# A change to a kernel

A Trainium2 kernel in raw Bass. Each change is traced through the code before it is run; then its result is given, and at the end why.

## The inputs

From the reference program:

~~~python
D_MODEL = 2048
BATCH = 1
SEQ = 512
DEPTH = 1
CHUNK = 64
Q_BLOCK = 128
N_MIXERS = 3
N_HEADS = 4
HEAD_DIM = 256
ATTN_WIDTH = N_HEADS * HEAD_DIM
DIFF_QK_DIM = HEAD_DIM // 2
D_FF = -(-8 * D_MODEL // (3 * 256)) * 256
RMS_EPS = 1e-6
DIFF_EPS = 1e-5
ALIBI_MAX_EXP = 8.0
HI = lax.Precision.HIGHEST
kernel_name = "chunk_causal_hybrid_fox_stickbreak_diffattn"
_drawn_inputs = setup_inputs
def setup_inputs(seed: int = 0) -> dict:
    key = jax.random.key(seed)
    keys = jax.random.split(key, 20)
    D, H, A = D_MODEL, N_HEADS, ATTN_WIDTH
    n_fox = len(range(0, DEPTH, N_MIXERS))
    n_sb = len(range(1, DEPTH, N_MIXERS))
    n_diff = len(range(2, DEPTH, N_MIXERS))
    def nrm(i, shape, scale):
        return jax.random.normal(keys[i], shape, jnp.float32) * scale
    return {
        "x": nrm(0, (BATCH, SEQ, D), 1.0),
        "norm_mix": 1.0 + nrm(1, (DEPTH, D), 0.02),
        "fox_w_in": nrm(2, (n_fox, D, 3 * A + H), D ** -0.5),
        "fox_b_f": 2.0 + nrm(3, (n_fox, H), 0.5),
        "fox_w_out": nrm(4, (n_fox, A, D), A ** -0.5),
        "sb_w_in": nrm(5, (n_sb, D, 3 * A), D ** -0.5),
        "sb_w_out": nrm(6, (n_sb, A, D), A ** -0.5),
        "diff_w_in": nrm(7, (n_diff, D, 3 * A), D ** -0.5),
        "diff_lambda_q1": nrm(8, (n_diff, DIFF_QK_DIM), 0.1),
        "diff_lambda_k1": nrm(9, (n_diff, DIFF_QK_DIM), 0.1),
        "diff_lambda_q2": nrm(10, (n_diff, DIFF_QK_DIM), 0.1),
        "diff_lambda_k2": nrm(11, (n_diff, DIFF_QK_DIM), 0.1),
        "diff_subln": 1.0 + nrm(12, (n_diff, HEAD_DIM), 0.02),
        "diff_w_out": nrm(13, (n_diff, A, D), A ** -0.5),
        "norm_ffn": 1.0 + nrm(14, (DEPTH, D), 0.02),
        "ffn_w_gate_up": nrm(15, (DEPTH, D, 2 * D_FF), D ** -0.5),
        "ffn_w_down": nrm(16, (DEPTH, D_FF, D), D_FF ** -0.5),
        "final_norm": 1.0 + nrm(17, (D,), 0.02),
    }
def setup_inputs(seed=0):
    import zlib
    import numpy as np
    out = dict(_drawn_inputs(seed))
    spreads = {}
    factors = {'norm_mix': 4.331, 'norm_ffn': 4.0, 'final_norm': 2.822}
    for name, (base, spread) in spreads.items():
        noise = np.random.default_rng([zlib.crc32(name.encode()), seed]).standard_normal(out[name].shape)
        drawn = base * np.exp(spread * noise) if base else spread * noise
        out[name] = __import__('jax').numpy.asarray(drawn.astype(out[name].dtype))
    for name, factor in factors.items():
        out[name] = (out[name] * factor).astype(out[name].dtype)
    return out
~~~

## The kernel

This version passes the check below. Parts that the changes do not touch are left out, as marked.

~~~python
from contextlib import ExitStack
import concourse.bass as bass
from concourse import mybir
F32 = mybir.dt.float32
F32R = mybir.dt.float32r
ALU = mybir.AluOpType
ACT = mybir.ActivationFunctionType
AX = mybir.AxisListType.X
P = 128
SLAB = 2048
RAW = 3
RING = 2
BANK = 512
# ... lines 14 to 18 left out
class At:
    def __init__(self, off, per=0, i=0):
        assert per % (RAW * RING) == 0
        self.off, self.per, self.i = off, per, i
        self.raw, self.ring = off % RAW, off % RING
    def count(self, more=0):
        return self.per * self.i + (self.off + more)
    def landed(self):
        return (16 * (self.per // RAW)) * self.i + 16 * (self.off // RAW + 1)
    def plus(self, j):
        return At(self.off + j, self.per, self.i)
# ... lines 30 to 62 stand in the diff
         ("B11", 1): (2, 1), ("B12", 1): (3, 1), ("B22", 1): (4, 2), ("B21", 1): (5, 2),
         ("B11", 2): (0, 2), ("B12", 2): (1, 2), ("B22", 2): (4, 3), ("B21", 2): (5, 3),
         ("B11", 3): (2, 2), ("B12", 3): (3, 2), ("B22", 3): (4, 4), ("B21", 3): (5, 4),
         ("down", 0): (1, 3), ("down", 1): (0, 3), ("down", 2): (4, 5), ("down", 3): (3, 3),
         ("down", 4): (5, 5), ("down", 5): (2, 3), ("down", 6): (4, 6), ("down", 7): (3, 4)}
SLOT_LOADS_0 = (2, 2, 3, 4, 5, 4)
SLOT_LOADS = (3, 3, 3, 4, 6, 5)
def fox_layer(nc, x, norm_mix, w_in, b_f, w_out, norm_ffn, w_gu, w_down, norm_out, out):
    _, S, D = x.shape
# ... lines 72 to 75 left out
    NT, ND = S // P, D // P
    NH = HD // P
    NK = A // P
    NC = D // BANK
    OWN = (3, 2)
    G = 4
# ... lines 82 to 84 left out
    FIRST_WO = PER_HEAD * H
    FIRST_FFN = FIRST_WO + 2 * NC
# ... lines 87 to 100 left out
    with ExitStack() as ctx:
        def sb(name, shape, dt=F32):
            return ctx.enter_context(nc.sbuf_tensor(name, shape, dt))
        def sem(name):
            return ctx.enter_context(nc.semaphore(name))
        def f32(ap):
            return ap.bitcast(F32)
# ... lines 108 to 110 left out
        split = [sb(f"split_{n}", [P, RING, SLAB], F32R) for n in ("hi", "lo")]
        raw = sb("raw", [P, RAW, SLAB])
        oT = [sb(f"oT_{n}", [P, NK, S], F32R) for n in ("hi", "lo")]
        with ExitStack() as later:
            def over(name, cols, dt=F32):
                return later.enter_context(nc.sbuf_tensor(name, [P, cols], dt))
            xres_flat = over("xres", NT * D)
            s3 = [over(f"s3_{n}", 4 * S, F32R) for n in ("hi", "lo")]
            qq = over("qq", 2 * HALF)
            cc = over("cc", S)
            ga = over("ga", S)
# ... lines 122 to 124 left out
        with ExitStack() as later:
            over("under_sy", NT * D + 3 * S)
            sy = over("sy", S)
            over("under_sz", 3 * S)
            sz = over("sz", S)
# ... lines 130 to 156 left out
        ps = ctx.enter_context(nc.psum_tensor("ps", [P, 8, BANK], F32))
        PROJ = (0, 1)
        PVB = (2, 3)
        GATE = PVB[0]
        SC = (4, 5, 6, 7)
        YB = ((0, 1, 7, 4), (2, 3, 5, 6))
        GU = ((2, 3), (0, 1))
        def flat(t):
            return t[:, :, :].rearrange("p a b -> p (a b)")
        h_ffn = [flat(t).rearrange("p (h k t) -> p h k t", k=ND, t=HALF) for t in hT]
        def quarter(part, h, second):
            return flat(hT[part])[:, (2 * h + second) * SLAB:(2 * h + second + 1) * SLAB]
        aT = [quarter(part, 1, 0).rearrange("p (f s) -> p f s", s=S) for part in range(2)]
        A11, A12, A22, S1, S2, S3, S4 = (
            [quarter(part, 0, 0) for part in range(2)], [quarter(part, 0, 1) for part in range(2)],
            [quarter(part, 1, 1) for part in range(2)],
            [flat(oT[part])[:, 0:SLAB] for part in range(2)], [flat(oT[part])[:, SLAB:2 * SLAB] for part in range(2)],
# ... lines 174 to 185 stand in the diff
            return counted(G0_PRODUCTS, G_PRODUCTS, r, more)
        def highs(r, more):
            return counted(G0_HIGHS, G_HIGHS, r, more)
        def y_before(r):
            return NT * NC if r is None else NT * NC * r + 2 * NT * NC
        def n_unit_parts(r):
            return G0_HIGHS if r is None else G_HIGHS
        def place(r, name, i):
            return (LOADS_0 if r is None else LOADS)[name, i]
        def wait_loaded(eng, r, name, i):
            n, nth_load = place(r, name, i)
# ... lines 197 to 203 stand in the diff
        bf_in = sem("bf_in")
        raw_in = [sem(f"raw_in{i}") for i in range(RAW)]
        part_in = [sem(f"part_in{i}") for i in range(6)]
        out_done = sem("out_done")
        hi_ready = sem("hi_ready")
        lo_ready = sem("lo_ready")
# ... lines 210 to 250 left out
        t_hi = sem("t_hi")
        t_lo = sem("t_lo")
        highs_read = sem("highs_read")
        product = sem("product")
        s_sum = sem("s_sum")
        s_hi = sem("s_hi")
        s_lo = sem("s_lo")
# ... lines 258 to 261 left out
        silu_done = sem("silu_done")
        a_done = sem("a_done")
        a_hi = sem("a_hi")
        a_ready = sem("a_ready")
# ... lines 266 to 282 left out
        def nth(cb, tb, last=True):
# ... lines 284 to 298 left out
        def turned(norm, tb, q):
            if norm == 0 and tb == 1:
                return (PROJ + PVB)[q], 0
            before = tb - 1 if norm or tb != 2 else 0
# ... lines 303 to 307 left out
        def wait_used(eng, at):
            n = at.off
            if n < FIRST_WO:
                eng.wait_ge(slab_used, at.per * at.i + (n + 1))
            elif n < FIRST_FFN:
                cb, second = divmod(n - FIRST_WO, 2)
                if second:
                    eng.wait_ge(y_done, NT * (cb + 1))
                else:
                    eng.wait_ge(slab_used, FIRST_WO + cb + 1)
            else:
                eng.wait_ge(slab_used, FIRST_WO + NC + (n - FIRST_FFN) + 1)
# ... lines 320 to 325 left out
        def _(sp):
            def load(at, view, source, first=False):
                if not first:
                    sp.wait_ge(lo_ready, at.count(1 - RAW))
                sp.dma_start(view, source).then_inc(raw_in[at.raw], 16)
# ... lines 331 to 339 left out
            for tb in range(NT):
                sp.dma_start(xres[:, tb, :], x_v[:, tb, :]).then_inc(x_in[tb], 16)
# ... lines 342 to 344 left out
                if tb == 1:
                    with nc.allow_non_contiguous_dma(reason="the gate's four columns"):
                        sp.dma_start(wf[:], w_in_v[:, :, 3 * A:3 * A + H]).then_inc(wf_in, 16)
            sp.dma_start(bf_all[:], b_f.rearrange("a h -> (a h)").partition_broadcast(P)).then_inc(bf_in, 16)
# ... lines 349 to 355 left out
            for j in range(2):
                load(At(FIRST_FFN + j), tile_of(At(FIRST_FFN + j), P), w_gu_v[:, :, j * F:j * F + P])
            def load_part(r, name, i):
                n, _ = place(r, name, i)
                if name == "down":
                    cb, second = divmod(i, 2)
                    k = 2 * second if r is None else G * r + (G + 2 * second)
# ... lines 363 to 370 stand in the diff
                    source = w_gu_v[:, QK8 * second:QK8 * second + QK8, bass.ds(col, P)]
                    view = slot(n).rearrange("p (k n) -> p k n", n=P)
                sp.dma_start(view, source).then_inc(part_in[n], 16)
# ... lines 374 to 391 stand in the diff
                        sp.wait_ge(t_lo, parts(r, n - 8))
                        load_part(r, name, u)
                for at in every[:-1]:
                    u, end = at.u, at.u == G - 2
                    sp.wait_ge(t_sum, at.sums(3))
                    load_part(r, "B22", u + 1)
                    if not (end and is_last(r)):
                        sp.wait_ge(t_lo, at.part(4))
                        load_part(r, *(("down", 0) if end else ("B12", u + 2)))
                    sp.wait_ge(t_sum, at.sums(4))
                    load_part(r, "B21", u + 1)
                    sp.wait_ge(t_lo, at.part(6))
# ... lines 404 to 407 left out
            def load_group(r):
                load_units(r)
                at = units(r)[-1]
                sp.wait_ge(t_sum, at.sums(3))
                load_part(r, "down", 2)
                sp.wait_ge(t_lo, at.part(4))
                load_part(r, "down", 3)
                sp.wait_ge(t_sum, at.sums(4))
                load_part(r, "down", 4)
                sp.wait_ge(t_lo, at.part(6))
                load_part(r, "down", 5)
                for i in (6, 7):
                    sp.wait_ge(t_lo, parts(r, n_unit_parts(r) + i - 3))
# ... lines 421 to 432 left out
            sp.wait_ge(t_sum, at.sums(4))
            load_last(1)
            sp.wait_ge(t_lo, at.part(6))
            load_last(2)
            sp.wait_ge(lo_ready, LAST + 1)
            load_last(3)
            for tb in range(NT):
                for q, ready, count in ((1, out_act, 1), (3, out_dve, 1), (0, out_dve, 2), (2, out_act, 2)):
                    sp.wait_ge(ready, 2 * tb + count)
                    sp.dma_start(out_v[:, tb, q * BANK:(q + 1) * BANK], y(tb, q)).then_inc(out_done, 16)
            sp.wait_ge(out_done, 16 * NT * NC)
        @block.gpsimd
        def _(pool):
# ... lines 446 to 460 left out
            def step(ins):
                nonlocal steps
                steps += 1
                ins.then_inc(var_step, 1)
                pool.wait_ge(var_step, steps)
# ... lines 466 to 504 left out
        def _(act):
# ... lines 506 to 615 left out
            for cb in range(NC):
                act.dma_start(xres[:, :, cb * BANK:(cb + 1) * BANK],
                              x_v[:, :, cb * BANK:(cb + 1) * BANK]).then_inc(x_in[cb], 16)
# ... lines 619 to 642 left out
            take_hT(1, NT - 1)
            def finish(tb):
                act.wait_ge(rstd_ready, NT * 2 + tb + 1)
                for cb in (1, 2):
                    act.wait_ge(weighted, weighed(cb, tb))
                    nc.scalar.activation(y(tb, cb), y(tb, cb), ACT.Copy,
# ... lines 649 to 654 stand in the diff
                        act.wait_ge(product, products_done(r, n_unit_parts(r) + (n - n_unit_parts(r)) // 2))
                    else:
                        act.wait_ge(y_done, y_before(r) + NT * ((n - n_unit_parts(r)) // 2))
                elif r is None:
                    wait_used(act, At(FIRST_FFN))
                elif n == 0:
# ... lines 661 to 667 stand in the diff
            def sum_hi(at, e):
                act.wait_ge(t_sum, at.sums((0, 1, 2, 0, 3, 0, 4)[e]))
                part_hi(at.r, at.first + e, slot(place(at.r, "B12" if e == 4 else "B11", at.u)[0]))
            def down_hi(r, i):
                plain_hi(r, n_unit_parts(r) + i, "down", i)
# ... lines 673 to 686 stand in the diff
            def unit(at, before, then):
                if before:
                    gate_two(before)
# ... lines 690 to 696 stand in the diff
                plain_hi(at.r, at.first + 5, "B21", at.u)
                sum_hi(at, 6)
                if then:
                    plain_hi(at.r, then.first, "B11", then.u)
                elif is_last(at.r):
                    last_hi(0)
# ... lines 703 to 724 left out
            def last_hi(cb):
                act.wait_ge(raw_in[LAST_RAW[cb]], LAST_LANDED[cb])
                at = units(GROUPS - 2)[-1]
                if cb < 2:
                    act.wait_ge(product, at.product((3, 6)[cb]))
                else:
                    act.wait_ge(y_done, y_before(at.r) + NT * (cb - 1))
                nc.scalar.activation(split[0][:, LAST_RING[cb], :], raw[:, LAST_RAW[cb], :],
                                     ACT.Copy).then_inc(hi_ready, 1)
            def sum_piece(i):
                c = slice(i * S, (i + 1) * S)
                act.wait_ge(s_sum, 6 * i + 3)
                nc.scalar.activation(S1[0][:, c], sy[:], ACT.Copy).then_inc(s_hi, 1)
                act.wait_ge(s_sum, 6 * i + 5)
                nc.scalar.activation(S2[0][:, c], sy[:], ACT.Copy).then_inc(s_hi, 1)
                act.wait_ge(s_sum, 6 * i + 6)
                act.wait_ge(s_lo, 3 * i + 2)
                nc.scalar.activation(S3[0][:, c], qq[:], ACT.Copy).then_inc(s_hi, 1)
            def fourth_piece(i):
# ... lines 744 to 769 stand in the diff
            with act.Fori(0, GROUPS - 2) as r:
                group(r, r + 1)
            all_units(GROUPS - 2)
            at = units(GROUPS - 2)[-1]
            gate_two(at)
            last_hi(1)
            act_hi(at.r, at.u, ga[:])
# ... lines 777 to 785 left out
        def _(dve):
            def split_lo(at):
                dve.wait_ge(hi_ready, at.count(1))
                nc.vector.tensor_tensor(split[1][:, at.ring, :], raw[:, at.raw, :],
                                        f32(split[0][:, at.ring, :]), ALU.subtract).then_inc(lo_ready, 1)
            def take_hT(norm, tb):
                for q in range(4):
                    n = 4 * NT * norm + 4 * tb + q
                    dve.wait_ge(hT_hi, n + 1)
                    nc.vector.tensor_tensor(turned_to(1, norm, tb, q),
                                            ps[:, turned(norm, tb, q)[0], :].rearrange("p (c t) -> p c t", t=P),
                                            f32(turned_to(0, norm, tb, q)),
                                            ALU.subtract).then_inc(hT_done, 1)
            def normalise(norm, tb):
# ... lines 800 to 802 left out
                for q in range(OWN[norm]):
                    if tb:
                        dve.wait_ge(h_turned, 4 * NT * norm + 4 * tb + q - 3)
                    nc.vector.scalar_tensor_tensor(tmp[:, q, :], y(tb, q),
                                                   rstd[:, tb:tb + 1], gain[:, q * BANK:(q + 1) * BANK],
                                                   ALU.mult, ALU.mult).then_inc(h_ready, 1)
            def softmax(h):
# ... lines 810 to 816 left out
                for tb in range(NT):
# ... lines 818 to 820 left out
                    nc.vector.tensor_scalar(tmp_row(tb), tmp_row(tb), rinv[:, tb:tb + 1], None,
                                            ALU.mult).then_inc(p_ready, 1)
# ... lines 823 to 924 left out
            def add(count, cb, bank, tb):
                dve.wait_ge(y_done, count)
                part = y(tb, cb)
                nc.vector.tensor_tensor(part, ps[:, bank, :], part, ALU.add).then_inc(added, 1)
# ... lines 929 to 950 left out
            def finish(tb):
                dve.wait_ge(rstd_ready, NT * 2 + tb + 1)
                dve.wait_ge(gain_in, 16 * 3)
                nc.vector.scalar_tensor_tensor(y(tb, NC - 1), y(tb, NC - 1), rstd[:, tb:tb + 1],
                                               gain_out[:, (NC - 1) * BANK:NC * BANK],
                                               ALU.mult, ALU.mult).then_inc(out_dve, 1)
                dve.wait_ge(weighted, tb + 1)
                nc.vector.tensor_scalar(y(tb, 0), y(tb, 0), rstd[:, tb:tb + 1], None,
                                        ALU.mult).then_inc(out_dve, 1)
            def part_lo(r, n, source):
                dve.wait_ge(t_hi, parts(r, n + 1))
                if n >= 2:
                    if n - 2 < n_unit_parts(r):
                        dve.wait_ge(product, products_done(r, n - 1))
                    elif n % 2 == 0:
                        dve.wait_ge(product, products_done(r, n_unit_parts(r) + (n - n_unit_parts(r)) // 2))
                    else:
                        dve.wait_ge(y_done, y_before(r) + NT * ((n - n_unit_parts(r)) // 2))
                elif r is None:
                    wait_used(dve, At(FIRST_FFN))
                elif n == 0:
# ... lines 972 to 978 stand in the diff
                named_lo(at.r, at.first + e, ("B11", "B11", "B11", "B22", "B12", "B21", "B11")[e], at.u)
            def down_lo(r, i):
                named_lo(r, n_unit_parts(r) + i, "down", i)
            def sum_of(at, into, other):
                x1, x2 = (slot(place(at.r, name, at.u)[0]) for name in (into, other))
                nc.vector.tensor_tensor(x1, x1, x2, ALU.add).then_inc(t_sum, 1)
            def first_sum(at):
                dve.wait_ge(t_lo, at.part(0))
                wait_loaded(dve, at.r, "B12", at.u)
                sum_of(at, "B11", "B12")
            def second_sum(at):
                dve.wait_ge(t_lo, at.part(1))
                wait_loaded(dve, at.r, "B22", at.u)
                sum_of(at, "B11", "B22")
# ... lines 993 to 1002 stand in the diff
                                        ALU.subtract).then_inc(a_ready, 1)
            def unit(at, before, then):
                unit_lo(at, 1)
# ... lines 1006 to 1019 stand in the diff
                dve.wait_ge(product, at.product(2))
                dve.wait_ge(a_done, counted(4, 4, at.r, at.u))
                nc.vector.tensor_tensor(cc[:, 0:HALF], qq[:, HALF:2 * HALF], bank(at, 0),
                                        ALU.subtract).then_inc(combined, 1)
                unit_lo(at, 4)
                dve.wait_ge(product, at.product(3))
                dve.wait_ge(combined, at.combined(1))
                nc.vector.tensor_tensor(cc[:, 0:HALF], bank(at, 2), cc[:, 0:HALF], ALU.add).then_inc(combined, 1)
                unit_lo(at, 5)
                dve.wait_ge(t_lo, at.part(2))
                sum_of(at, "B11", "B21")
                dve.wait_ge(product, at.product(4))
                nc.vector.tensor_tensor(cc[:, HALF:S], qq[:, HALF:2 * HALF], bank(at, 0),
                                        ALU.subtract).then_inc(combined, 1)
                unit_lo(at, 6)
                dve.wait_ge(product, at.product(5))
                dve.wait_ge(a_ready, counted(4, 4, at.r, at.u))
                nc.vector.tensor_tensor(ga[:, 0:HALF], bank(at, 3), qq[:, 0:HALF], ALU.add).then_inc(combined, 1)
# ... lines 1038 to 1066 left out
            def last_lo(cb):
                dve.wait_ge(hi_ready, LAST + cb + 1)
                nc.vector.tensor_tensor(split[1][:, LAST_RING[cb], :], raw[:, LAST_RAW[cb], :],
                                        f32(split[0][:, LAST_RING[cb], :]), ALU.subtract).then_inc(lo_ready, 1)
            def step(out, in0, in1, op):
                nc.vector.tensor_tensor(out, in0, in1, op).then_inc(s_sum, 1)
            def low(out, source, hi, count):
                dve.wait_ge(s_hi, count)
                nc.vector.tensor_tensor(out, source, hi, ALU.subtract).then_inc(s_lo, 1)
            def sum_piece(i):
                c = slice(i * S, (i + 1) * S)
                if i:
                    dve.wait_ge(s_lo, 3 * i - 1)
                step(sy[:], f32(A22[0][:, c]), f32(A22[1][:, c]), ALU.add)
                if i:
                    third_low(i - 1)
                    dve.wait_ge(s_lo, 3 * i)
                step(qq[:], f32(A21[0][:, c]), f32(A21[1][:, c]), ALU.add)
                dve.wait_ge(s_sum, 6 * i + 2)
                step(sy[:], qq[:], sy[:], ALU.subtract)
                step(sz[:], f32(A11[0][:, c]), f32(A11[1][:, c]), ALU.add)
                low(S1[1][:, c], sy[:], f32(S1[0][:, c]), 3 * i + 1)
                dve.wait_ge(s_sum, 6 * i + 4)
                dve.wait_ge(s_lo, 3 * i + 1)
                step(sy[:], sy[:], sz[:], ALU.subtract)
                step(qq[:], sz[:], qq[:], ALU.subtract)
                low(S2[1][:, c], sy[:], f32(S2[0][:, c]), 3 * i + 2)
            def third_low(i):
                c = slice(i * S, (i + 1) * S)
# ... lines 1096 to 1129 stand in the diff
            all_units(GROUPS - 2)
            at = units(GROUPS - 2)[-1]
            act_out(at.r, at.u, at.silu(2))
            last_lo(1)
            act_lo(at.r, at.u, ga[:])
            for cb, tb in LAST_DOWN:
# ... lines 1136 to 1140 left out
        def _(pe):
            def products(bank, stationary, moving, tiles, first=True, last=True):
                for t in tiles:
                    for sp, mp in PASSES:
                        ins = nc.tensor.matmul(bank, stationary(sp, t), moving(mp, t),
# ... lines 1146 to 1148 left out
            def turn(norm, tb):
                for q in range(4):
# ... lines 1151 to 1154 left out
                    for c in range(4):
                        ins = nc.tensor.transpose(ps[:, bank, c * P:(c + 1) * P],
                                                  tmp[:, q, c * P:(c + 1) * P], ident[:])
                    ins.then_inc(h_turned, 1)
            ALL = slice(0, S)
            EARLY, LATE = slice(0, S // 2), slice(S // 2, S)
            def project(at, bank, tokens=ALL, tiles=range(ND)):
                pe.wait_ge(lo_ready, at.count(1))
# ... lines 1163 to 1175 left out
            def turn_v(h):
                pe.wait_ge(v_taken, VV * h + VV)
                for b in range(2):
                    for tb in (2 * b, 2 * b + 1):
                        for d in range(NH):
                            col = (tb % 2) * HD + d * P
                            ins = nc.tensor.transpose(ps[:, PVB[b], col:col + P], vT[:, d, tb * P:(tb + 1) * P],
                                                      ident[:])
                    ins.then_inc(vt_done, 1)
            def turn_p(h):
                pe.wait_ge(p_ready, NT * h + NT)
                for b in range(PT_BANKS):
                    for s in (s for s in pt_at if pt_at[s][0] == b):
                        for tb in range(s, NT):
                            col = pt_at[s][1] + (tb - s) * P
                            ins = nc.tensor.transpose(ps[:, SC[b], col:col + P],
                                                      tmp_row(tb)[:, s * P:(s + 1) * P], ident[:])
                    ins.then_inc(pt_done, 1)
            def weigh_v(h):
                pe.wait_ge(v_ready, 2 * h + 2)
                for n, s in enumerate(pt_at):
                    b, col = pt_at[s]
                    pe.wait_ge(pt_ready, PT_BANKS * h + (b + 1))
                    for d in range(NH):
                        ins = products(ps[:, PVB[d], s * P:S], lambda part, k: v[part][:, k, d * P:(d + 1) * P],
# ... lines 1201 to 1220 left out
            def stay_warm(n):
                for _ in range(n):
                    ins = nc.tensor.matmul(ps[:, PROJ[0], :], warm[:, 0:P], warm, start=True, stop=True)
                ins.then_inc(warmed, 1)
            padded = [pad(0), pad(1)]
            def gate(tokens, tiles):
# ... lines 1227 to 1248 left out
            project(first.plus(1), PROJ[1]).then_inc(slab_used, 1)
# ... lines 1250 to 1261 left out
            pe.wait_ge(lo_ready, wo.count(2))
# ... lines 1263 to 1273 left out
            for tb in range(NT):
                ins = mix(0, tb, late, last=True)
                ins.then_inc(y_done, 1)
            def half(cb, part, tb):
                pe.wait_ge(lo_ready, wo.plus(2 * cb + part).count(1))
                if part == 0 and cb >= 2:
                    pe.wait_ge(sq_done, NT + NT * (cb - 2) + tb + 1)
                ins = mix(cb, tb, range(4 * part, 4 * part + 4), first=part == 0, last=part == 1)
                if part == 1:
                    ins.then_inc(y_done, 1)
                elif tb == NT - 1:
                    ins.then_inc(slab_used, 1)
# ... lines 1286 to 1294 left out
                    turn(1, 1)
            turn(1, 2)
            def early(at, bank, h, tiles=range(ND)):
                pe.wait_ge(lo_ready, at.count(1))
                return products(ps[:, bank, h * HALF:(h + 1) * HALF], lambda part, k: slab(split, at, part, k, P),
                                lambda part, k: h_ffn[part][:, h, k, :], tiles, first=tiles[0] == 0,
# ... lines 1301 to 1345 stand in the diff
                half_product(at, 1)
# ... lines 1347 to 1353 stand in the diff
                half_product(at, 3)
# ... lines 1355 to 1361 stand in the diff
                pe.wait_ge(combined, at.combined(3))
                half_product(at, 6)
            def bank_free(r, cb, tb, last=False):
                before = nth(cb - 1, tb, last) if cb else nth(NC - 1, tb, last=False) - NT * NC
                pe.wait_ge(added, y_before(r) + before)
# ... lines 1367 to 1373 stand in the diff
                    unit(at)
                for cb in range(NC):
                    for second in range(2):
                        pe.wait_ge(t_lo, parts(r, n_unit_parts(r) + 2 * cb + second + 1))
                        if cb == 0:
                            pe.wait_ge(a_ready, counted(4, 4, r, 2 * second + 2))
                        for tb in range(NT):
                            if second == 0:
                                bank_free(r, cb, tb)
                            ins = down(r, cb, second, tb)
                            if second:
                                ins.then_inc(y_done, 1)
                        if second == 0:
                            ins.then_inc(product, 1)
            at = At(FIRST_FFN)
            pe.wait_ge(hT_done, 4 * NT + 4 * (NT // 2))
            early(at, GU[0][0], 0)
            early(at.plus(1), GU[0][1], 0, range(0, ND // 2))
            turn(1, 3)
            early(at.plus(1), GU[0][1], 0, range(ND // 2, ND))
# ... lines 1394 to 1401 stand in the diff
            r = GROUPS - 2
            for at in units(r):
                unit(at)
            def last_down(cb, tb, tiles, start=True, stop=True):
                return products(ps[:, down_bank(cb, tb, True), :],
                                lambda part, k: aT[part][:, k, tb * P:(tb + 1) * P],
                                lambda part, k: split[part][:, LAST_RING[cb], k * BANK:(k + 1) * BANK],
                                tiles, first=start, last=stop)
            pe.wait_ge(a_ready, counted(4, 4, r, G - 1))
            pe.wait_ge(lo_ready, LAST + 1)
# ... lines 1412 to 1414 left out
            pe.wait_ge(a_ready, counted(4, 4, r, G))
            for tb in range(2):
                last_down(0, tb, [G - 1], start=False).then_inc(y_done, 1)
            for cb, tb in LAST_DOWN[2:]:
                pe.wait_ge(lo_ready, LAST + cb + 1)
                if cb < NC - 1:
                    bank_free(r, cb, tb, last=True)
                last_down(cb, tb, range(G)).then_inc(y_done, 1)
# ... lines 1423 to 1439 left out
~~~

## The check

Each version is built for the chip and then run in the instruction-level simulator with its race detector on. The run must end, and the outputs must be finite and agree with the reference within bounds. A version can fail by a data race, a semaphore race, a deadlock, NaN or inf, wrong values, a read of memory that it has not written, or a refusal by the build. The simulator fills memory that was never written with NaN and refuses most reads of bytes that still belong to an earlier tile. The race detector takes semaphore waits and drains, with what follows from them, as order. Queue order serves between TensorE's matmuls and transposes, except in the row-tile case below; on another engine it does not order a compute instruction's write after an earlier compute instruction's read, whatever the distance. It also counts as data races, when nothing orders them, two engines on one PSUM bank and 32-partition quadrant, reads included; two matmuls from different row tiles of one tiling mode into one bank and quadrant; and two Pool instructions in which different Q7 cores both read or both write the same 16 partitions, the cores being counted from each operand's start partition. A wait on an engine's compute instruction covers its earlier compute instructions. Most reads of SBUF or PSUM bytes last written under another tensor's name are refused, padding included.

## Change 1, to the kernel above

~~~diff
--- before.py
+++ after.py
@@ -30,33 +30,34 @@
 HALF = 256
 QK8 = 8
 PART = 1024
-G0_PARTS, G_PARTS = 26, 36
-G0_PRODUCTS, G_PRODUCTS = 22, 32
-G0_HIGHS, G_HIGHS = 18, 28
+PLAIN = 3
+G0_PARTS, G_PARTS = 23, 36
+G0_PRODUCTS, G_PRODUCTS = 19, 32
+G0_HIGHS, G_HIGHS = 15, 28
 def counted(first, per, r, more):
     return more if r is None else per * r + (first + more)
 class Unit:
     def __init__(self, r, u):
         self.r, self.u = r, u
-        self.nth = u - 2 if r is None else u
-        self.first = 4 + 7 * self.nth if r is None else 7 * u
+        self.nth = u - PLAIN if r is None else u
+        self.first = 8 + 7 * self.nth if r is None else 7 * u
     def part(self, e):
         return counted(G0_PARTS, G_PARTS, self.r, self.first + e + 1)
     def product(self, e):
         return counted(G0_PRODUCTS, G_PRODUCTS, self.r, self.first + e + 1)
     def sums(self, j):
-        return counted(8, 16, self.r, 4 * self.nth + j)
+        return counted(4, 16, self.r, 4 * self.nth + j)
     def combined(self, j):
-        return counted(8, 16, self.r, 4 * self.nth + j)
+        return counted(4, 16, self.r, 4 * self.nth + j)
     def copied(self, j):
-        return counted(4, 8, self.r, 2 * self.nth + j)
+        return counted(2, 8, self.r, 2 * self.nth + j)
     def silu(self, j):
-        return 2 + 2 * self.nth + j if self.r is None else 8 * self.r + (6 + 2 * self.nth + j)
+        return PLAIN + 2 * self.nth + j if self.r is None else 8 * self.r + (PLAIN + 2 + 2 * self.nth + j)
     def act(self):
         return counted(4, 4, self.r, self.u + 1)
-LOADS_0 = {("B11", 2): (0, 1), ("B12", 2): (1, 1), ("B22", 2): (4, 2), ("B21", 2): (5, 2),
+LOADS_0 = {("plain", 0): (2, 1), ("plain", 1): (3, 1), ("plain", 2): (4, 1), ("plain", 3): (5, 1),
+           ("plain", 4): (0, 1), ("plain", 5): (1, 1), ("plain", 6): (4, 2), ("plain", 7): (5, 2),
            ("B11", 3): (2, 2), ("B12", 3): (3, 2), ("B22", 3): (4, 3), ("B21", 3): (5, 3),
-           ("gate", 0): (2, 1), ("gate", 1): (3, 1), ("up", 0): (4, 1), ("up", 1): (5, 1),
            ("down", 0): (1, 2), ("down", 1): (0, 2), ("down", 2): (4, 4), ("down", 3): (3, 3),
            ("down", 4): (5, 4), ("down", 5): (2, 3), ("down", 6): (4, 5), ("down", 7): (3, 4)}
 LOADS = {("B11", 0): (0, 1), ("B12", 0): (1, 1), ("B22", 0): (4, 1), ("B21", 0): (5, 1),
@@ -174,12 +175,13 @@
             [s3[part][:, :] for part in range(2)], [split[part][:, 1, :] for part in range(2)])
         A21 = [quarter(part, 1, 0) for part in range(2)]
         SEVEN = ((A11, 0), (S1, 1), (S2, 0), (S4, 2), (S3, 0), (A12, 3), (A22, 0))
-        def bank_of(u, which):
-            return (PROJ + PVB)[(u + which) % 4]
+        def bank_of(at, which):
+            return (PROJ + PVB)[((0 if at.r is None else at.u) + which) % 4]
         def slot(n):
             return flat(raw)[:, n * PART:(n + 1) * PART]
-        def ring(part, n):
-            return split[part][:, 0, (n % 2) * PART:(n % 2 + 1) * PART]
+        def ring(r, part, n):
+            at = (n + G0_PARTS) % 2 if r is None else n % 2
+            return split[part][:, 0, at * PART:(at + 1) * PART]
         def parts(r, more):
             return counted(G0_PARTS, G_PARTS, r, more)
         def products_done(r, more):
@@ -197,7 +199,7 @@
             eng.wait_ge(part_in[n], 16 * nth_load if r is None else (16 * SLOT_LOADS[n]) * r
                         + 16 * (SLOT_LOADS_0[n] + nth_load))
         def units(r):
-            return [Unit(r, u) for u in range(2 if r is None else 0, G)]
+            return [Unit(r, u) for u in range(PLAIN if r is None else 0, G)]
         x_in = [sem(f"x_in{i}") for i in range(NT)]
         gain_in = sem("gain_in")
         wf_in = sem("wf_in")
@@ -363,8 +365,8 @@
                     source = w_down_v[:, bass.ds(k, 2), cb * BANK:(cb + 1) * BANK]
                     view = slot(n).rearrange("p (k n) -> p k n", n=BANK)
                 else:
-                    if r is None and name in ("gate", "up"):
-                        up, second, u = name == "up", i, 1
+                    if name == "plain":
+                        up, second, u = i % 4 >= 2, i % 2, 1 + i // 4
                     else:
                         up, second, u = name in ("B12", "B22"), name in ("B21", "B22"), i
                     col = u * P + up * F if r is None else (G * P) * r + (G * P + u * P + up * F)
@@ -374,18 +376,14 @@
             def load_units(r):
                 every = units(r)
                 if r is None:
-                    sp.wait_ge(lo_ready, FIRST_FFN)
-                    load_part(r, "gate", 0)
-                    load_part(r, "gate", 1)
-                    sp.wait_ge(lo_ready, FIRST_FFN + 1)
-                    load_part(r, "up", 0)
-                    load_part(r, "up", 1)
-                    sp.wait_ge(lo_ready, FIRST_FFN + 2)
-                    load_part(r, "B11", 2)
-                    load_part(r, "B12", 2)
-                    for n, (name, u) in enumerate((("B11", 3), ("B12", 3), ("B22", 2), ("B21", 2))):
-                        sp.wait_ge(t_lo, n + 1)
-                        load_part(r, name, u)
+                    for part in range(3):
+                        sp.wait_ge(lo_ready, FIRST_FFN + part)
+                        load_part(r, "plain", 2 * part)
+                        load_part(r, "plain", 2 * part + 1)
+                    for n, name, i in ((1, "B11", 3), (2, "B12", 3), (3, "plain", 6), (4, "plain", 7), (5, "down", 1),
+                                       (6, "down", 0), (7, "B22", 3), (8, "B21", 3)):
+                        sp.wait_ge(t_lo, n)
+                        load_part(r, name, i)
                 else:
                     for n, name, u in ((1, "B12", 0), (2, "B11", 0), (5, "B21", 0), (6, "B11", 1), (7, "B22", 0),
                                        (8, "B12", 1)):
@@ -649,6 +647,8 @@
                                          scale=rstd[:, tb:tb + 1]).then_inc(out_act, 1)
             def part_hi(r, n, source):
                 if n >= 2:
+                    if r is None and n < 9:
+                        act.wait_ge(t_lo, n - 1)
                     if n - 2 < n_unit_parts(r):
                         act.wait_ge(highs_read, highs(r, n - 1))
                     elif n % 2 == 0:
@@ -661,7 +661,7 @@
                     act.wait_ge(product, products_done(r, 0))
                 else:
                     act.wait_ge(y_done, y_before(r))
-                nc.scalar.activation(ring(0, n), source, ACT.Copy).then_inc(t_hi, 1)
+                nc.scalar.activation(ring(r, 0, n), source, ACT.Copy).then_inc(t_hi, 1)
             def plain_hi(r, n, name, i):
                 wait_loaded(act, r, name, i)
                 part_hi(r, n, slot(place(r, name, i)[0]))
@@ -673,14 +673,14 @@
             def copy_q(at, j):
                 act.wait_ge(product, at.product(j))
                 act.wait_ge(combined, at.combined(0))
-                nc.scalar.activation(qq[:, j * HALF:(j + 1) * HALF], ps[:, bank_of(at.u, j), 0:HALF],
+                nc.scalar.activation(qq[:, j * HALF:(j + 1) * HALF], ps[:, bank_of(at, j), 0:HALF],
                                      ACT.Copy).then_inc(q_copied, 1)
             def gate_one(at):
                 act.wait_ge(combined, at.combined(4))
                 nc.scalar.activation(ga[:, 0:HALF], ga[:, 0:HALF], ACT.Silu).then_inc(silu_done, 1)
             def gate_two(at):
                 act.wait_ge(product, at.product(6))
-                nc.scalar.activation(ga[:, HALF:S], ps[:, bank_of(at.u, 0), 0:HALF], ACT.Silu).then_inc(silu_done, 1)
+                nc.scalar.activation(ga[:, HALF:S], ps[:, bank_of(at, 0), 0:HALF], ACT.Silu).then_inc(silu_done, 1)
             def act_hi(r, f, source):
                 act.wait_ge(a_done, counted(4, 4, r, f + 1))
                 nc.scalar.activation(aT[0][:, f, :], source, ACT.Copy).then_inc(a_hi, 1)
@@ -690,7 +690,9 @@
                 sum_hi(at, 2)
                 copy_q(at, 0)
                 if before:
-                    act_hi(at.r, before.u, ga[:, :])
+                    act_hi(at.r, at.u - 1, ga[:, :])
+                elif at.r is None:
+                    act_hi(None, 2, sy[:])
                 plain_hi(at.r, at.first + 3, "B22", at.u)
                 copy_q(at, 1)
                 sum_hi(at, 4)
@@ -744,26 +746,33 @@
                 act.wait_ge(s_sum, 24 + 3 * i + 3)
                 if i == 0:
                     wait_used(act, At(FIRST_FFN + 1))
-                nc.scalar.activation(S4[0][:, i * S:(i + 1) * S], qq[:], ACT.Copy).then_inc(s_hi, 1)
-            for i in range(3):
-                sum_piece(i)
-            plain_hi(None, 0, "gate", 0)
-            plain_hi(None, 1, "gate", 1)
-            sum_piece(3)
+                nc.scalar.activation(S4[0][:, i * S:(i + 1) * S], (sy, sz)[i % 2][:], ACT.Copy).then_inc(s_hi, 1)
+            sum_piece(0)
+            plain_hi(None, 0, "plain", 0)
+            plain_hi(None, 1, "plain", 1)
+            sum_piece(1)
+            plain_hi(None, 2, "plain", 2)
+            sum_piece(2)
             wait_used(act, At(FIRST_FFN))
             nc.scalar.activation(ga[:], ps[:, GU[0][0], :], ACT.Silu).then_inc(silu_done, 1)
-            plain_hi(None, 2, "up", 0)
+            sum_piece(3)
+            plain_hi(None, 3, "plain", 3)
             fourth_piece(0)
-            plain_hi(None, 3, "up", 1)
             act.wait_ge(product, 2)
             nc.scalar.activation(cc[:], ps[:, GU[1][0], :], ACT.Silu).then_inc(silu_done, 1)
             fourth_piece(1)
-            plain_hi(None, 4, "B11", 2)
+            plain_hi(None, 4, "plain", 4)
             fourth_piece(2)
             fourth_piece(3)
-            sum_hi(Unit(None, 2), 1)
-            act.wait_ge(product, 4)
-            act.wait_ge(s_lo, 12)
+            plain_hi(None, 5, "plain", 5)
+            plain_hi(None, 6, "plain", 6)
+            plain_hi(None, 7, "plain", 7)
+            act.wait_ge(product, 6)
+            act.wait_ge(s_lo, 16)
+            nc.scalar.activation(sy[:], ps[:, GU[0][0], :], ACT.Silu).then_inc(silu_done, 1)
+            plain_hi(None, 8, "B11", 3)
+            sum_hi(Unit(None, 3), 1)
+            act.wait_ge(product, 8)
             act_hi(None, 0, ga[:])
             act_hi(None, 1, cc[:])
             group(None, 0)
@@ -972,7 +981,7 @@
                     dve.wait_ge(product, products_done(r, 0))
                 else:
                     dve.wait_ge(y_done, y_before(r))
-                nc.vector.tensor_tensor(ring(1, n), source, f32(ring(0, n)), ALU.subtract).then_inc(t_lo, 1)
+                nc.vector.tensor_tensor(ring(r, 1, n), source, f32(ring(r, 0, n)), ALU.subtract).then_inc(t_lo, 1)
             def named_lo(r, n, name, i):
                 part_lo(r, n, slot(place(r, name, i)[0]))
             def unit_lo(at, e):
@@ -993,10 +1002,17 @@
             def combine(at, out, j, in0, in1, op):
                 nc.vector.tensor_tensor(out, in0, in1, op).then_inc(combined, 1)
             def bank(at, which):
-                return ps[:, bank_of(at.u, which), 0:HALF]
+                return ps[:, bank_of(at, which), 0:HALF]
             def act_out(r, f, count):
                 dve.wait_ge(silu_done, count)
                 nc.vector.tensor_tensor(ga[:], ga[:], cc[:], ALU.mult).then_inc(a_done, 1)
+            def plain_out(f, into):
+                dve.wait_ge(silu_done, f + 1)
+                if f:
+                    dve.wait_ge(product, 4 * f)
+                else:
+                    wait_used(dve, At(FIRST_FFN + 1))
+                nc.vector.tensor_tensor(into[:], ps[:, GU[f % 2][1], :], into[:], ALU.mult).then_inc(a_done, 1)
             def act_lo(r, f, source):
                 dve.wait_ge(a_hi, counted(4, 4, r, f + 1))
                 nc.vector.tensor_tensor(aT[1][:, f, :], source, f32(aT[0][:, f, :]),
@@ -1006,14 +1022,18 @@
                 second_sum(at)
                 if before:
                     act_out(at.r, before.u, before.silu(2))
+                elif at.r is None:
+                    plain_out(2, sy)
+                    act_lo(None, 0, ga[:])
                 unit_lo(at, 2)
                 if before:
-                    act_lo(at.r, before.u, ga[:])
+                    act_lo(at.r, at.u - 1, ga[:])
                 elif at.r is None:
-                    act_lo(None, 0, ga[:])
                     act_lo(None, 1, cc[:])
                     dve.wait_ge(a_ready, 2)
                 unit_lo(at, 3)
+                if at.r is None:
+                    act_lo(None, 2, sy[:])
                 dve.wait_ge(t_sum, at.sums(2))
                 sum_of(at, "B12", "B22")
                 dve.wait_ge(q_copied, at.copied(2))
@@ -1096,34 +1116,42 @@
                 low(S3[1][:, c], qq[:], f32(S3[0][:, c]), 3 * i + 3)
             def fourth_piece(i):
                 c = slice(i * S, (i + 1) * S)
-                dve.wait_ge(s_lo, 12 + i)
-                step(qq[:], f32(A12[0][:, c]), f32(A12[1][:, c]), ALU.add)
+                into = (sy, sz)[i % 2][:]
+                dve.wait_ge(s_lo, 12 + max(i - 1, 0))
+                step(into, f32(A12[0][:, c]), f32(A12[1][:, c]), ALU.add)
                 dve.wait_ge(s_sum, 24 + 3 * i + 1)
-                step(qq[:], qq[:], f32(S2[0][:, c]), ALU.add)
+                step(into, into, f32(S2[0][:, c]), ALU.add)
                 dve.wait_ge(s_sum, 24 + 3 * i + 2)
-                step(qq[:], qq[:], f32(S2[1][:, c]), ALU.add)
-                low(S4[1][:, c], qq[:], f32(S4[0][:, c]), 12 + i + 1)
+                step(into, into, f32(S2[1][:, c]), ALU.add)
+            def fourth_low(i):
+                c = slice(i * S, (i + 1) * S)
+                low(S4[1][:, c], (sy, sz)[i % 2][:], f32(S4[0][:, c]), 12 + i + 1)
             dve.wait_ge(hT_done, 4 * NT * 2)
-            for i in range(3):
-                sum_piece(i)
-            named_lo(None, 0, "gate", 0)
-            named_lo(None, 1, "gate", 1)
+            sum_piece(0)
+            named_lo(None, 0, "plain", 0)
+            named_lo(None, 1, "plain", 1)
+            sum_piece(1)
+            sum_piece(2)
+            named_lo(None, 2, "plain", 2)
             sum_piece(3)
             third_low(3)
-            dve.wait_ge(silu_done, 1)
-            wait_used(dve, At(FIRST_FFN + 1))
-            nc.vector.tensor_tensor(ga[:], ps[:, GU[0][1], :], ga[:], ALU.mult).then_inc(a_done, 1)
-            named_lo(None, 2, "up", 0)
+            plain_out(0, ga)
+            named_lo(None, 3, "plain", 3)
             fourth_piece(0)
-            named_lo(None, 3, "up", 1)
             fourth_piece(1)
-            unit_lo(Unit(None, 2), 0)
-            first_sum(Unit(None, 2))
+            fourth_low(0)
+            named_lo(None, 4, "plain", 4)
             fourth_piece(2)
+            fourth_low(1)
             fourth_piece(3)
-            dve.wait_ge(silu_done, 2)
-            dve.wait_ge(product, 4)
-            nc.vector.tensor_tensor(cc[:], ps[:, GU[1][1], :], cc[:], ALU.mult).then_inc(a_done, 1)
+            fourth_low(2)
+            named_lo(None, 5, "plain", 5)
+            fourth_low(3)
+            plain_out(1, cc)
+            named_lo(None, 6, "plain", 6)
+            named_lo(None, 7, "plain", 7)
+            unit_lo(Unit(None, 3), 0)
+            first_sum(Unit(None, 3))
             group(None, 0)
             with dve.Fori(0, GROUPS - 2) as r:
                 group(r, r + 1)
@@ -1301,45 +1329,49 @@
                                 last=tiles[-1] == ND - 1)
             def plain_part(n, bank, second):
                 pe.wait_ge(t_hi, n + 1)
+                if n == 4:
+                    pe.wait_ge(silu_done, 1)
+                if n == 6:
+                    pe.wait_ge(a_done, 1)
                 out = ps[:, bank, :].rearrange("p (h t) -> p h t", t=HALF)
                 for k in range(QK8):
                     for part in range(2):
-                        ins = nc.tensor.matmul(out, ring(0, n)[:, k * P:(k + 1) * P], h_ffn[part][:, :, QK8 * second + k, :],
+                        ins = nc.tensor.matmul(out, ring(None, 0, n)[:, k * P:(k + 1) * P], h_ffn[part][:, :, QK8 * second + k, :],
                                                start=second == 0 and k == 0 and part == 0, stop=False)
                 ins.then_inc(highs_read, 1)
                 pe.wait_ge(t_lo, n + 1)
                 for k in range(QK8):
-                    ins = nc.tensor.matmul(out, ring(1, n)[:, k * P:(k + 1) * P], h_ffn[0][:, :, QK8 * second + k, :],
+                    ins = nc.tensor.matmul(out, ring(None, 1, n)[:, k * P:(k + 1) * P], h_ffn[0][:, :, QK8 * second + k, :],
                                            start=False, stop=second == 1 and k == QK8 - 1)
                 ins.then_inc(product, 1)
             def half_product(at, e):
                 tokens, which = SEVEN[e]
                 n = at.first + e
-                out = ps[:, bank_of(at.u, which), 0:HALF]
+                out = ps[:, bank_of(at, which), 0:HALF]
                 fresh = which or e == 0
                 pe.wait_ge(t_hi, at.part(e))
                 for k in range(QK8):
                     for part in range(2):
-                        ins = nc.tensor.matmul(out, ring(0, n)[:, k * P:(k + 1) * P],
+                        ins = nc.tensor.matmul(out, ring(at.r, 0, n)[:, k * P:(k + 1) * P],
                                                tokens[part][:, k * HALF:(k + 1) * HALF],
                                                start=bool(fresh) and k == 0 and part == 0, stop=False,
                                                skip_group_check=True)
                 ins.then_inc(highs_read, 1)
                 pe.wait_ge(t_lo, at.part(e))
                 for k in range(QK8):
-                    ins = nc.tensor.matmul(out, ring(1, n)[:, k * P:(k + 1) * P],
+                    ins = nc.tensor.matmul(out, ring(at.r, 1, n)[:, k * P:(k + 1) * P],
                                            tokens[0][:, k * HALF:(k + 1) * HALF],
                                            start=False, stop=k == QK8 - 1, skip_group_check=True)
                 ins.then_inc(product, 1)
             def unit(at):
-                first = at.r is None and at.nth == 0
+                first = at.r is None
                 if first:
-                    pe.wait_ge(silu_done, 1)
+                    pe.wait_ge(silu_done, 2)
                 else:
                     pe.wait_ge(q_copied, at.copied(0))
                 half_product(at, 0)
                 if first:
-                    pe.wait_ge(a_done, 1)
+                    pe.wait_ge(a_done, 2)
                     pe.wait_ge(s_lo, 12)
                 else:
                     pe.wait_ge(combined, at.combined(-2))
@@ -1347,7 +1379,7 @@
                 pe.wait_ge(q_copied, at.copied(1))
                 half_product(at, 2)
                 if first:
-                    pe.wait_ge(silu_done, 2)
+                    pe.wait_ge(silu_done, 3)
                     pe.wait_ge(s_lo, 16)
                 else:
                     pe.wait_ge(combined, at.combined(0))
@@ -1355,7 +1387,7 @@
                 pe.wait_ge(combined, at.combined(1))
                 half_product(at, 4)
                 if first:
-                    pe.wait_ge(a_done, 2)
+                    pe.wait_ge(a_done, 3)
                 else:
                     pe.wait_ge(silu_done, at.silu(0))
                 half_product(at, 5)
@@ -1367,7 +1399,7 @@
             def down(r, cb, second, tb):
                 n = n_unit_parts(r) + 2 * cb + second
                 return products(ps[:, SC[tb], :], lambda part, k: aT[part][:, k, tb * P:(tb + 1) * P],
-                                lambda part, k: ring(part, n)[:, (k - 2 * second) * BANK:(k - 2 * second + 1) * BANK],
+                                lambda part, k: ring(r, part, n)[:, (k - 2 * second) * BANK:(k - 2 * second + 1) * BANK],
                                 [2 * second, 2 * second + 1], first=second == 0, last=second == 1)
             def group(r):
                 for at in units(r):
@@ -1394,8 +1426,8 @@
             pe.wait_ge(hT_done, 4 * NT * 2)
             early(at, GU[0][0], 1).then_inc(slab_used, 1)
             early(at.plus(1), GU[0][1], 1).then_inc(slab_used, 1)
-            for n in range(4):
-                plain_part(n, GU[1][n // 2], n % 2)
+            for n in range(8):
+                plain_part(n, GU[(n // 4 + 1) % 2][n // 2 % 2], n % 2)
             group(None)
             with pe.Fori(0, GROUPS - 2) as r:
                 group(r)
~~~

### Trace

1. The diff, in order.
 - Constants: `PLAIN = 3`; G0 parts 23, products 19, highs 15. `Unit` bases change, and `LOADS_0` is rewritten.
 - `bank_of(at, which)` starts at bank 0 for r None. `ring(r, part, n)` gets a parity shift.
 - `units(None)` is now only u=3.
 - SP: the `plain` source columns and a new load order over `t_lo`.
 - ACT: an extra `t_lo` wait in `part_hi`, `act_hi(None, 2, sy[:])`, `fourth_piece` reading `sy`/`sz` instead of `qq`, a third plain Silu into `sy`, and a reordered preamble.
 - DVE: `plain_out`, `fourth_piece` into `sy`/`sz`, `fourth_low`, and a reordered preamble.
 - PE: two waits in `plain_part`, eight plain parts, and raised first-unit waits.

2. Constants. Plain parts are n=0..7, the unit is n=8..14, and down is n=15..22. That gives 23 parts, 15 highs and 8+7+4=19 products. Silu totals 3+2=5, matching `PLAIN + 2`. Sums and combined are 4 each, copied 2. All agree.

3. Ring parity. For r None, n=22 gives (22+23)%2=1 and the next group's n=0 gives 0. The alternation is unbroken across the boundary.

4. Loads per slot.
 - slot 0: plain4, down1 (2)
 - slot 1: plain5, down0 (2)
 - slot 2: plain0, B11, down5 (3)
 - slot 3: plain1, B12, down3, down7 (4)
 - slot 4: plain2, plain6, B22, down2, down6 (5)
 - slot 5: plain3, plain7, B21, down4 (4)

 These match `SLOT_LOADS_0`. The reuse waits also fit: `t_lo` 1 frees slot 2, 2 frees 3, 3 frees 4, 4 frees 5, 5 frees 0 (down1), 6 frees 1 (down0), 7 frees 4 and 8 frees 5. For r=0, B12 waits for 23+1-8=16, which is down0 in slot 1. Correct.

5. Could ACT overwrite a high half that DVE still reads? For n=2..8, `act.wait_ge(t_lo, n - 1)` covers part n-2. At n=9, `sum_hi` waits for sum 1, which DVE issues after `unit_lo` of n=8, so part 7 is covered.

6. PSUM banks.
 - f=0 holds banks 2,3; f=1 holds 0,1; f=2 holds 2,3.
 - Part 4 into bank 2 waits for `silu_done` 1, and part 6 into bank 3 waits for `a_done` 1.
 - The unit takes bank 0 after Silu 2, bank 1 after `a_done` 2, bank 2 after Silu 3 and bank 3 after `a_done` 3. Each previous reader is finished.

7. Deadlock in the new preamble?
 - DVE order is sum0, lo0, lo1, sum1, sum2, lo2, sum3, third_low, plain_out 0, lo3, fourth 0, fourth 1, low0, lo4, and so on.
 - ACT order is sum0, hi0, hi1, sum1, hi2, sum2, Silu, sum3, hi3, fourth 0, Silu, fourth 1, hi4, and so on.
 - ACT hi4 needs `t_lo` 3 and highs 3, both earlier. DVE low0 needs `s_hi` 13, from ACT fourth 0. Then fourth 2 needs `s_lo` 13, fourth 3 needs 14, and hi6 needs `t_lo` 5, all produced earlier. The Silu into `sy` needs product 6 and `s_lo` 16.
 - No cycle shows in the printed lines.

8. Do `sy`/`sz` have ordered reuse among themselves? `fourth_piece(2)` rewrites `sy` after `s_lo` 13. That is `fourth_low(0)`, which itself waited for ACT's copy through `s_hi` 13. Piece 3 over `sz` waits for 14 likewise. The Silu into `sy` waits for `s_lo` 16. DVE multiplies it after `silu_done` 3, and ACT reads it after `a_done` 3. These accesses are ordered.

9. What bytes are `sy` and `sz`? The first block allocates `over("xres", NT * D)` = 8192 columns, then `s3_hi` and `s3_lo` of 4*512 = 2048 each. So `s3_hi` is columns 8192..10240 and `s3_lo` is 10240..12288 from the base. That stack closes.
 The second block takes `over("under_sy", NT * D + 3 * S)` = 9728, so `sy` is 9728..10240. Then `under_sz` is 10240..11776 and `sz` is 11776..12288. All are 4-byte columns.
 Hence `sy` is exactly columns 3S..4S of `s3_hi`, and `sz` the same columns of `s3_lo`. Both are piece 3 of `S3 = [s3[part][:, :] ...]`.

10. Does the original agree with that overlay? In `sum_piece`, ACT waits `act.wait_ge(s_lo, 3 * i + 2)` before writing `S3[0][:, c]` from `qq`. That value marks the end of DVE's read of `sy` for S2, which matters for i=3 only because S3's high piece 3 lands on `sy`. Afterwards the old `fourth_piece` worked in `qq` and left `sy`/`sz` alone.

11. The new order after that. ACT's `sum_piece(3)` writes `S3[0][:, 1536:2048]`, the bytes of `sy`. DVE's `third_low(3)` writes `S3[1][:, 1536:2048]`, the bytes of `sz`, bringing `s_lo` to 12.
 Then `fourth_piece(0)` runs `step(into, ...)` with `into` = `sy[:]`, after `dve.wait_ge(s_lo, 12 + max(i - 1, 0))`. Piece 1 writes `sz`, piece 2 `sy`, piece 3 `sz`. Later the third Silu and `plain_out(2, sy)` write `sy` again. S3 piece 3 is lost, and no printed line rewrites it.

12. Is S3 read later? `SEVEN` has `(S3, 0)` at e=4. `half_product(at, 4)` reads `tokens[part][:, k * HALF:(k + 1) * HALF]` for k up to 7. k=6 and 7 cover columns 1536..2048, exactly piece 3 in both parts. Unit 3 of the first group gets there, as do all later units.

13. Is that read ordered after the writes, or is it a race? PE waits for `t_hi` at part e=4. ACT issues that part after `act_hi(None, 2, sy[:])`, which waited for `a_done` 3, and after sum 3 on DVE, which follows all `fourth_piece` steps. The writes precede the read, so no race arises here. The read under `s3_hi` meets bytes last written as `sy`, which the simulator refuses; `s3_lo` meets `sz`.

14. Could an earlier refusal occur? `fourth_piece` writes `sy` or `sz` whole before reading it, and `under_sy` is never touched in printed lines. `qq`, `cc` and `ga` lie beyond 12288 and do not overlap. The `aT` writes over A21 follow product 8 and `s_lo` 16, after every printed reader of A21's quarter.

15. Weighing. Counts, slots, banks and waits close. The certain fault is the reuse of `sy`/`sz` after S3 piece 3 was stored there: at e=4 of the first Strassen unit, PE reads `s3` bytes that now belong to `sy` and `sz`. The run is expected to stop there with a refused read. Without the refusal, the values would be wrong.

Verdict before the run: it reads memory that it has not written, or goes out of bounds (chance of passing: 4 in 100).

### Result

The version read memory that it had not written, or went out of bounds.

~~~text
RuntimeError: Attempt to read data for sbuf tensor s3_hi (id: 15) accessed memory that's potentially conflicting with
  - sy (line 117, 
~~~

## Trying a fix

Steps 9 to 13 found it: the refused `s3_hi` (id 15) and `sy` (line 117, message cut there) are step 9's shared columns. Scratch outside `s3` is needed: `qq` and a later-filled `cc` for the fourth pieces, `ga` after `a_ready` 1 for the third gate.

~~~diff
--- before.py
+++ after.py
@@ -693,5 +693,5 @@
                     act_hi(at.r, at.u - 1, ga[:, :])
                 elif at.r is None:
-                    act_hi(None, 2, sy[:])
+                    act_hi(None, 2, ga[:])
                 plain_hi(at.r, at.first + 3, "B22", at.u)
                 copy_q(at, 1)
@@ -747,5 +747,5 @@
                 if i == 0:
                     wait_used(act, At(FIRST_FFN + 1))
-                nc.scalar.activation(S4[0][:, i * S:(i + 1) * S], (sy, sz)[i % 2][:], ACT.Copy).then_inc(s_hi, 1)
+                nc.scalar.activation(S4[0][:, i * S:(i + 1) * S], (qq, cc)[i % 2][:], ACT.Copy).then_inc(s_hi, 1)
             sum_piece(0)
             plain_hi(None, 0, "plain", 0)
@@ -759,6 +759,4 @@
             plain_hi(None, 3, "plain", 3)
             fourth_piece(0)
-            act.wait_ge(product, 2)
-            nc.scalar.activation(cc[:], ps[:, GU[1][0], :], ACT.Silu).then_inc(silu_done, 1)
             fourth_piece(1)
             plain_hi(None, 4, "plain", 4)
@@ -766,9 +764,9 @@
             fourth_piece(3)
             plain_hi(None, 5, "plain", 5)
+            act.wait_ge(product, 2)
+            act.wait_ge(s_lo, 16)
+            nc.scalar.activation(cc[:], ps[:, GU[1][0], :], ACT.Silu).then_inc(silu_done, 1)
             plain_hi(None, 6, "plain", 6)
             plain_hi(None, 7, "plain", 7)
-            act.wait_ge(product, 6)
-            act.wait_ge(s_lo, 16)
-            nc.scalar.activation(sy[:], ps[:, GU[0][0], :], ACT.Silu).then_inc(silu_done, 1)
             plain_hi(None, 8, "B11", 3)
             sum_hi(Unit(None, 3), 1)
@@ -776,4 +774,6 @@
             act_hi(None, 0, ga[:])
             act_hi(None, 1, cc[:])
+            act.wait_ge(a_ready, 1)
+            nc.scalar.activation(ga[:], ps[:, GU[0][0], :], ACT.Silu).then_inc(silu_done, 1)
             group(None, 0)
             with act.Fori(0, GROUPS - 2) as r:
@@ -1024,6 +1024,6 @@
                     act_out(at.r, before.u, before.silu(2))
                 elif at.r is None:
-                    plain_out(2, sy)
                     act_lo(None, 0, ga[:])
+                    plain_out(2, ga)
                 unit_lo(at, 2)
                 if before:
@@ -1034,5 +1034,5 @@
                 unit_lo(at, 3)
                 if at.r is None:
-                    act_lo(None, 2, sy[:])
+                    act_lo(None, 2, ga[:])
                 dve.wait_ge(t_sum, at.sums(2))
                 sum_of(at, "B12", "B22")
@@ -1117,5 +1117,5 @@
             def fourth_piece(i):
                 c = slice(i * S, (i + 1) * S)
-                into = (sy, sz)[i % 2][:]
+                into = (qq, cc)[i % 2][:]
                 dve.wait_ge(s_lo, 12 + max(i - 1, 0))
                 step(into, f32(A12[0][:, c]), f32(A12[1][:, c]), ALU.add)
@@ -1126,5 +1126,5 @@
             def fourth_low(i):
                 c = slice(i * S, (i + 1) * S)
-                low(S4[1][:, c], (sy, sz)[i % 2][:], f32(S4[0][:, c]), 12 + i + 1)
+                low(S4[1][:, c], (qq, cc)[i % 2][:], f32(S4[0][:, c]), 12 + i + 1)
             dve.wait_ge(hT_done, 4 * NT * 2)
             sum_piece(0)
~~~

After S3 piece 3 is stored, no printed line writes `sy` or `sz`. `cc` takes its Silu only after `s_lo` 16, and `ga` only after `a_ready` 1; the later `ga` write already waits for `a_ready` 3. The moved Silu stands after part 5's high half, so `fourth_low(3)` can run. Remaining risks are the left-out lines, including earlier tenants of `cc`, and a second fault hidden by the refusal; a pass is likelier than not. Chance of passing: 77 in 100.

The patched version passed the check.

The pass confirms the cure: the scratch leaves `s3`, with two buffers, three plain units and the deferred low halves kept. It gives up the early second Silu, now after `s_lo` 16, and puts the third behind `a_ready` 1. No run tested a hunk alone, and it was not run on a chip. That `cc` has no earlier tenant still in use rested on left-out lines.

## Why change 1 failed

The deciding rule, that most reads of SBUF or PSUM bytes last written under another tensor's name are refused, is the check's. In the passing kernel `sum_piece(3)` was the last printed user of `sy` and `sz`: `fourth_piece` worked in `qq`, so the stored piece stayed whole until PE read it.

On a chip S3's piece would be overwritten too, giving wrong products (not run).

The trace in hindsight. The verdict before the run was right. Steps 9, 11 and 12 decided it and hold.

Step 9 assumed that the second stack starts again at the base of the first. The message confirms that overlay for `sy`; the one of `sz` on `s3_lo` stays arithmetic. Step 7 rested on printed lines only, as it said. The patched version passed, so no second fault showed behind the first.

To carry over. When a change gives a scratch buffer a new, later use, add up the columns of the overlapping allocation stacks and check that no tensor sharing those bytes holds values that are still to be read.
